# A change to a kernel

A Trainium2 kernel in raw Bass. Each change is traced through the code before it is run; then its result is given, and at the end why.

## The inputs

From the reference program:

~~~python
D_MODEL = 2048
BATCH = 1
SEQ = 128
DEPTH = 2
DEC_BATCH = 1
DEC_SEQ = 256
PAST_LEN = 128
GRID_W = 64
EXPAND = 2
E_MIX = EXPAND * D_MODEL
E_A = E_MIX // 2
E_B = E_MIX - E_A
HEAD_DIM = 128
N_HEADS_A = E_A // HEAD_DIM
NA_ROWS = 8
NA_COLS = 16
NA_QB = 16
NA_KS = NA_QB + NA_COLS
SHORT_CONV = 3
E_C = E_MIX
CONF_CONV = 31
N_EVEN = (DEPTH + 1) // 2
N_ODD = DEPTH // 2
ALPHA = (2.0 * DEPTH) ** 0.25
BETA = (8.0 * DEPTH) ** -0.25
LN_EPS = 1e-5
NEG_BIG = -1e30
kernel_name = "hybrid_natten_shortconv_conformer_dit_step"
_drawn_inputs = setup_inputs
def setup_inputs(seed: int = 0) -> dict:
    key = jax.random.key(seed)
    ks = jax.random.split(key, 24)
    f32 = jnp.float32
    nrm = lambda k, s: jax.random.normal(k, s, f32)
    return {
        "x_prompt": nrm(ks[0], (BATCH, SEQ, D_MODEL)),
        "x_sample": nrm(ks[1], (DEC_BATCH, DEC_SEQ, D_MODEL)),
        "cache_k": nrm(ks[2], (DEC_BATCH, N_EVEN, PAST_LEN, N_HEADS_A, HEAD_DIM)),
        "cache_v": nrm(ks[3], (DEC_BATCH, N_EVEN, PAST_LEN, N_HEADS_A, HEAD_DIM)),
        "c": nrm(ks[4], (DEC_BATCH, D_MODEL)),
        "c_ctx": nrm(ks[5], (D_MODEL,)),
        "w_ada": nrm(ks[6], (DEPTH, D_MODEL, 3 * D_MODEL)) * D_MODEL ** -0.5,
        "b_ada": nrm(ks[7], (DEPTH, 3 * D_MODEL)) * 0.01,
        "ln_g": 1.0 + 0.01 * nrm(ks[8], (DEPTH, D_MODEL)),
        "ln_b": 0.01 * nrm(ks[9], (DEPTH, D_MODEL)),
        "w_in_even": nrm(ks[10], (N_EVEN, D_MODEL, 4 * E_A + 4 * E_B)) * D_MODEL ** -0.5,
        "conv_short_w": nrm(ks[11], (N_EVEN, SHORT_CONV, E_B)) * SHORT_CONV ** -0.5,
        "rpb": 0.02 * nrm(ks[12], (N_EVEN, N_HEADS_A, 2 * NA_ROWS - 1, 2 * NA_COLS - 1)),
        "w_out_even": nrm(ks[13], (N_EVEN, E_MIX, D_MODEL)) * (E_MIX ** -0.5) * BETA,
        "w_in_odd": nrm(ks[14], (N_ODD, D_MODEL, 3 * E_C)) * D_MODEL ** -0.5,
        "conv_conf_w": nrm(ks[15], (N_ODD, CONF_CONV, E_C)) * CONF_CONV ** -0.5,
        "conv_conf_b": 0.01 * nrm(ks[16], (N_ODD, E_C)),
        "ln_conf_g": 1.0 + 0.01 * nrm(ks[17], (N_ODD, E_C)),
        "ln_conf_b": 0.01 * nrm(ks[18], (N_ODD, E_C)),
        "w_out_odd": nrm(ks[19], (N_ODD, E_C, D_MODEL)) * (E_C ** -0.5) * BETA,
    }
def setup_inputs(seed=0):
    import zlib
    import numpy as np
    out = dict(_drawn_inputs(seed))
    spreads = {}
    factors = {'cache_k': 4.48,
     'cache_v': 4.059,
     'b_ada': 5.251,
     'ln_g': 12.908,
     'ln_b': 12.911,
     'rpb': 200.0,
     'conv_conf_b': 23.292,
     'ln_conf_g': 200.0,
     'ln_conf_b': 200.0}
    for name, (base, spread) in spreads.items():
        noise = np.random.default_rng([zlib.crc32(name.encode()), seed]).standard_normal(out[name].shape)
        drawn = base * np.exp(spread * noise) if base else spread * noise
        out[name] = __import__('jax').numpy.asarray(drawn.astype(out[name].dtype))
    for name, factor in factors.items():
        out[name] = (out[name] * factor).astype(out[name].dtype)
    return out
~~~

## The kernel

This version passes the check below. Parts that the changes do not touch are left out, as marked.

~~~python
from contextlib import ExitStack
import concourse.bass as bass
from concourse import mybir
ALU = mybir.AluOpType
ACT = mybir.ActivationFunctionType
AX_X = mybir.AxisListType.X
F32 = mybir.dt.float32
F32R = mybir.dt.float32r
ds = bass.ds
P = 128
D = 2048
KD = D // P
TC, TL = 128, 256
T = TC + TL
E_MIX = 4096
KE = E_MIX // P
# ... lines 17 to 29 left out
RING = 4
# ... lines 31 to 38 left out
class Phase:
    def __init__(self, before, bodies, order, first=0):
        self.bodies, self.order = bodies, order
        self.kinds = [kind for kind, _, _ in order]
        self.weights = [(strip, part) for kind, strip, part in order if kind == "w"]
        self.maps = [(strip, part) for kind, strip, part in order if kind == "a"]
        self.nraw, self.nw, self.na = len(order), len(self.weights), len(self.maps)
        self.nstrips = len({strip for strip, _ in self.weights})
        self.parts = self.nw // self.nstrips if self.nw else 2
        self.raw0 = before.raw0 + before.nraw * before.bodies - first * self.nraw if before else 0
        self.w0 = before.w0 + before.nw * before.bodies - first * self.nw if before else 0
        self.a0 = before.a0 + before.na * before.bodies - first * self.na if before else 0
        self.strip0 = before.strip0 + before.nstrips * before.bodies - first * self.nstrips if before else 0
        self.pos = {kind: [r for r, k in enumerate(self.kinds) if k == kind] for kind in "wa"}
        assert self.raw0 % RING == self.w0 % RING == self.strip0 % RING == 0
        assert self.nraw % RING == self.nw % RING == self.nstrips % RING == 0
        assert len(set(self.kinds[-RING:])) == 1
    def raw(self, i, kind, k):
        n = len(self.pos[kind])
        r = self.pos[kind][k % n] + self.nraw * (k // n)
        return (self.raw0 + r) % RING, (self.raw0 + r) // RING + i * (self.nraw // RING)
    def w(self, i, k):
        return self.w0 + k + i * self.nw
# ... lines 62 to 68 left out
    def low(self, i, k):
        return k % 2, self.w0 // 2 + k // 2 + i * (self.nw // 2) + 1 + RING // 2
    def previous(self, r):
        if r >= RING:
            kind = self.kinds[r - RING]
            return kind, self.kinds[:r - RING].count(kind)
# ... lines 75 to 77 left out
GROUPS = KD // 4
# ... lines 79 to 91 left out
FIRST_PAIRS = [[(0, 0), (1, 0)], [(2, 0), (3, 0)], [(4, 0), (5, 0)], [(0, 1), (1, 1)], [(2, 1), (3, 1)], [(4, 1), (5, 1)]]
FIRST_PAIRS += PAIRS[6:]
FIRST = Phase(None, 1, [("w", s, q) for pair in FIRST_PAIRS for s, q in pair])
# ... lines 95 to 103 stand in the diff
_order = OUT_SLABS[:4]
for _m in range(4):
    _order = _order + [("a", 0, _m)] + OUT_SLABS[4 + 2 * _m:6 + 2 * _m]
# ... lines 107 to 117 left out
for _c in range(1, KE):
# ... lines 119 to 123 left out
while _gate < KE - 4:
# ... lines 125 to 127 left out
ODD = Phase(OUT0, 1, _order)
ODD_STRIP = {name: s for s, name in enumerate(ODD_STRIPS)}
ODD_LAST = [ODD.weights.index((s, 1)) for s in range(ODD.nstrips)]
PAIRS_ODD = ODD.nw // 2
NORM_FROM = ODD_TAIL // 2 + 5
NORM = {NORM_FROM + n: range(4 * n, 4 * n + 4) for n in range(KE // 4)}
SPLIT = {PAIRS_ODD - 2 + n: range(4 * n, 4 * n + 4) for n in range(KE // 4)}
def odd_ready(n):
    return [(s, name) for s, name in enumerate(ODD_STRIPS) if ODD_LAST[s] in (2 * n - 2, 2 * n - 1)]
OUT1 = Phase(ODD, 4, OUT_SLABS)
# ... lines 138 to 143 stand in the diff
EVEN_SECTIONS = [2, 1, 0, 3, 5, 6, 4, 7]
V_, K_, Q_, GA_, CG_, XIN_, BG_, GB_ = range(8)
ADDED = {}
# ... lines 147 to 150 left out
CALLS = (POOLED, KE - 2)
# ... lines 152 to 166 left out
def program(nc, xT, w_ada, w_in_even, w_out_even, w_in_odd, w_out_odd, params, ln_rows, conf_w, rpb,
            cache_k, cache_v, mask, ident, y, new_k, new_v):
    ctx = ExitStack()
    with ctx:
        sb = lambda name, shape, dt=F32: nc.alloc_sbuf_tensor(name, [P] + shape, dt)
        sem = lambda name: ctx.enter_context(nc.semaphore(name))
# ... lines 173 to 178 left out
        at, _ = arena("input_or_high", KE * T * 4)
        h_hi = placed("h_hi", [KD, T], F32R, at)
        h_lo = placed("h_lo", [KD, T], F32R, at + KD * T * 4)
        o_hi = placed("o_hi", [KE, T], F32R, at)
        at, _ = arena("mixed", KE * T * 4)
        o = placed("o", [KE, T], F32, at)
        o_lo = placed("o_lo", [KE, T], F32R, at)
        maps = [placed(f"map{m}", [2, CHUNK], F32, at + m * 8 * CHUNK) for m in range(MAP_RING)]
        raw = [sb(f"raw{s}", [SLAB_K, P]) for s in range(RING)]
        raw_flat = [r[:].rearrange("p t n -> p (t n)") for r in raw]
# ... lines 189 to 245 left out
        cw = scratch("cw", [KE, TAPS])
# ... lines 247 to 255 left out
        gate_rows = placed("gate_rows", [2, D], F32, rows_at)
        g_row = placed("g_row", [D], F32, rows_at + 2 * D * 4)
        b_row = placed("b_row", [D], F32, rows_at + 3 * D * 4)
        at = rows_at + 4 * D * 4
        chunk_stats = scratch("chunk_stats", [TILES, OUT1.bodies * 6])
        tile_mean_var = scratch("tile_mean_var", [TILES, 2])
        deviation, rstd_tile, shift_tile = (scratch(n, [TILES]) for n in ("deviation", "rstd_tile", "shift_tile"))
        eps, eps_root = scratch("eps", [1]), scratch("eps_root", [1])
        gate_turned = scratch("gate_turned", [P])
        bank = [nc.alloc_psum_tensor(f"bank{b}", [P, 512], F32) for b in range(8)]
        STRIP = bank[0:4]
        B_V, B_S0, B_S1, B_MISC = 4, 5, 6, 7
        acc = [bank[b][:, 0:PADW - 2 * HALO] for b in (B_V, B_MISC)]
        mean_bank, rstd_bank = bank[B_V][:, 0:T], bank[B_MISC][:, 0:T]
# ... lines 270 to 276 stand in the diff
            return FIRST_SLOTS[k] if ph is FIRST and k < FIRST.nw else ph.w(0, k) % RING
        def strip_of(ph, s):
# ... lines 279 to 284 stand in the diff
            return row[:, i * WIDE:(i + 1) * WIDE].rearrange("p (a b) -> p a b", b=P)
        def par_of(name):
            a, b = PARAMS[name]
# ... lines 288 to 293 left out
        lo_ready = [sem("lo_ready_even"), sem("lo_ready_odd")]
# ... lines 295 to 297 left out
        x_landed = [sem(f"x_landed{j}") for j in range(GROUPS)]
# ... lines 299 to 303 left out
        gates_stored, gates_landed = [sem(f"gates_stored{e}") for e in range(2)], [sem(f"gates_landed{e}") for e in range(4)]
# ... lines 305 to 313 left out
        head_done, context_found = sem("head_done"), sem("context_found")
        k_top, q_top, cache_top, cache_split = (sem(n) for n in ("k_top", "q_top", "cache_top", "cache_split"))
        skewed, bias_landed, cache_landed, bias_ready = (
            sem(n) for n in ("skewed", "bias_landed", "cache_landed", "bias_ready"))
        x_tiles_ready, x_turned = sem("x_tiles_ready"), sem("x_turned")
        gate_spread, gate_copied = sem("gate_spread"), sem("gate_copied")
        gate_known, gate_stored, gate_rows_landed, g_row_landed, b_row_landed = (
            sem(n) for n in ("gate_known", "gate_stored", "gate_rows_landed", "g_row_landed", "b_row_landed"))
        tile_done, tile_gated, chunk_ready, chunk_counted, chunk_weighted = (
            sem(n) for n in ("tile_done", "tile_gated", "chunk_ready", "chunk_counted", "chunk_weighted"))
        var_known, deviation_known, shift_known, shifted, scaled_out = (
            sem(n) for n in ("var_known", "deviation_known", "shift_known", "shifted", "scaled_out"))
        b_kept = sem("b_kept")
        applied, weighted_last, applied_last = (sem(n) for n in ("applied", "weighted_last", "applied_last"))
        eps_ready, rstd_tile_ready = sem("eps_ready"), sem("rstd_tile_ready")
        kv_stored, kt_free, y_stored = sem("kv_stored"), sem("kt_free"), sem("y_stored")
# ... lines 330 to 337 left out
        inv_var_ready, rstd_ready = sem("inv_var_ready"), sem("rstd_ready")
        sums_ready, mean_col_ready, mean_spread, rstd_spread = (
            sem(n) for n in ("sums_ready", "mean_col_ready", "mean_spread", "rstd_spread"))
        un_ready, us_ready, mixed_ready = (sem(n) for n in ("un_ready", "us_ready", "mixed_ready"))
# ... lines 342 to 344 left out
        def low_half(eng, ph, i, k):
# ... lines 346 to 348 left out
            eng.tensor_tensor(w_lo[mine][:], raw[slot][:], w_hi[mine][:].bitcast(F32), ALU.subtract)\
               .then_inc(lo_ready[k % 2], 1)
        block = ctx.enter_context(nc.Block())
        @block.sync
        def _(sp):
            sp.dma_start(par[:], params).then_inc(params_landed, 16)
            sp.dma_start(eyes[:], ident).then_inc(eye_landed, 16)
            for e in range(2):
                sp.sem_inc(lo_ready[e], RING // 2)
            sp.sem_inc(ada_used, RING)
            def load(ph, i, r, src):
                slot = (ph.raw0 + r) % RING
                kind, k = ph.previous(r)
                if kind == "w":
                    odd, value = ph.low(i, k)
                    sp.wait_ge(lo_ready[odd], value)
# ... lines 365 to 367 left out
                sp.dma_start(raw_flat[slot][:, 0:src.shape[1]], src).then_inc(raw_landed[slot], 16)
            def slab_of(ph, r, slabs, strip):
                return slabs[ds(strip, 1), ph.order[r][2]].rearrange("s p f -> (s p) f")
            def map_of(ph, r, chunk):
                return w_ada[ds(chunk, 1), ph.order[r][2]].rearrange("c p f -> (c p) f")
            def load_even(i, r, ph=EVEN):
                kind, s, _ = ph.order[r]
                if kind == "w":
                    load(ph, i, r, slab_of(ph, r, w_in_even, i + EVEN_SECTIONS[s] * KD))
                else:
                    load(ph, i, r, map_of(ph, r, i - 1 + 2 * GROUPS))
# ... lines 379 to 384 left out
            for n in range(len(MAPS)):
                load_map(n)
                if n in X_WITH_MAPS:
                    j = X_WITH_MAPS[n]
                    sp.dma_start(x[:, 4 * j:4 * j + 4, :], xT[:, 4 * j:4 * j + 4, :]).then_inc(x_landed[j], 16)
                for r in LOAD_WITH_MAPS.get(n, ()):
                    load_even(0, r, FIRST)
            for r in range(RAW_IN_START, FIRST.nraw):
                load_even(0, r, FIRST)
# ... lines 394 to 396 left out
            for i in range(OUT0.bodies):
                for r, (kind, s, q) in enumerate(OUT0.order):
                    if kind == "w":
                        load(OUT0, i, r, slab_of(OUT0, r, w_out_even, i * 4 + s))
                    else:
                        part_q, t = divmod(4 * i + q, 2)
                        load(OUT0, i, r, w_ada[2 * GROUPS + LATE_CHUNK, part_q][:, t * CHUNK:(t + 1) * CHUNK])
            for i in range(ODD.bodies):
                for r, (_, s, _) in enumerate(ODD.order):
                    kind, c = ODD_STRIPS[s]
                    load(ODD, i, r, slab_of(ODD, r, w_in_odd, c + "abg".index(kind) * KE))
            with sp.Fori(0, OUT1.bodies) as i:
                for r in range(OUT1.nraw):
                    load(OUT1, i, r, w_out_odd[ds(i, 1), r].rearrange("s p f -> (s p) f"))
            for n in range(TILES):
                for i in range(OUT1.bodies):
                    if i < BY_DVE[n]:
                        sp.wait_ge(applied, sum(BY_DVE[:n]) + i + 1)
# ... lines 415 to 421 stand in the diff
        def _(pe):
            for b in range(RING):
                pe.sem_inc(bank_free[b], 1)
            pe.sem_inc(mod_ready, 1)
            def slab(ph, i, k, hi, lo, blocks_ready=None, t0=0, t1=SLAB_K):
                s, q = ph.weights[k]
                b, value = ph.bank(i, s)
                out = (strip_of(ph, s) if ph is FIRST else STRIP[b])[:, 0:T]
                slot = slot_of(ph, k)
                odd, ready = ph.low(i, k)
                if t0 == 0:
                    if q == 0 and not (ph is FIRST and s in (CG_, XIN_)):
                        pe.wait_ge(bank_free[b], value)
                    pe.wait_ge(lo_ready[odd], ready)
# ... lines 436 to 466 left out
            def ahead(k, t0, t1):
                slab(FIRST, 0, k, h_hi, h_lo, (h_ready, 0), t0, t1)
            for j in range(TURNS):
                for q in range(0, PARTS, 2):
# ... lines 471 to 473 left out
                    for k, t in WITH_MAPS.get((j, q), ()):
# ... lines 475 to 550 left out
            def tile_step(i, k, half, n):
                c = 2 * k + half
                out, slot = bank[TILE_BANKS[i % 2][n]], OUT1.w(0, k) % RING
                high, low = (w[slot][:].rearrange("p t n -> p (t n)")[:, half * WIDE:(half + 1) * WIDE] for w in (w_hi, w_lo))
# ... lines 555 to 558 left out
            def tile_projection():
                for i in range(OUT1.bodies):
                    if i == 0:
                        for b in TILE_BANKS[0]:
                            pe.wait_ge(bank_free[b], OUT1.bank(0, b)[1])
                    elif i == 1:
                        pe.wait_ge(bank_free[3], OUT1.bank(0, 3)[1])
# ... lines 566 to 568 left out
                    for k in range(BY_TILE if last else OUT1.nw):
                        odd, ready = OUT1.low(i, k)
                        pe.wait_ge(lo_ready[odd], ready)
                        for half in range(2):
                            if i == 0:
                                pe.wait_ge(osplit_ready, KE + 2 * k + half + 1)
# ... lines 575 to 579 left out
                for n in range(TILES):
                    for k in range(BY_TILE, OUT1.nw):
                        if not n:
                            odd, ready = OUT1.low(OUT1.bodies - 1, k)
                            pe.wait_ge(lo_ready[odd], ready)
# ... lines 585 to 596 left out
            def token_moments(call, src, count):
# ... lines 598 to 608 left out
                pe.wait_ge(rstd_ready, call + 1)
# ... lines 610 to 629 left out
            for t in range(HIGH_FIRST):
                pe.wait_ge(top_ready, KD + t + 1)
                for k in range(3):
                    if not t:
                        odd, ready = ODD.low(0, k)
                        pe.wait_ge(bank_free[ODD.bank(0, k)[0]], ODD.bank(0, k)[1])
                        pe.wait_ge(lo_ready[odd], ready)
# ... lines 637 to 645 left out
            for k in range(6, ODD.nw):
# ... lines 647 to 652 left out
                if k == 2 * (KD + 4) + 1:
                    pe.wait_ge(gate_known, 1)
# ... lines 655 to 657 left out
                if k == ODD_TAIL + 6:
                    gathered(1)
                    last_blocks(1, o, (KE - 2, KE - 1), KE, u_ready, 0)
            tile_projection()
        @block.scalar
        def _(act):
            act.sem_inc(slab_used, RING)
            def split_high(ph, i, pair):
                for k in (2 * pair, 2 * pair + 1):
                    high_half(ph, i, k)
            def high_half(ph, i, k):
                slot, turn = ph.raw(i, "w", k)
                mine = slot_of(ph, k)
                act.wait_ge(raw_landed[slot], 16 * (turn + 1))
                if ph is not FIRST or k >= FIRST.nw:
                    act.wait_ge(slab_used, ph.w(i, k) + 1)
                elif k >= AHEAD:
                    act.wait_ge(slab_used, RING + k - AHEAD + 1)
                act.activation(w_hi[mine][:], raw[slot][:], ACT.Copy).then_inc(hi_ready, 1)
            act.wait_ge(params_landed, 16)
# ... lines 678 to 687 stand in the diff
                act.activation(sgb[:], STRIP[GB_ % RING][:, 0:T], ACT.Silu).then_inc(bank_free[GB_ % RING], 1)
            def even_head(i, first):
                ph = FIRST if first else EVEN
# ... lines 691 to 697 left out
                if first:
                    high_half(FIRST, 0, 12)
# ... lines 700 to 711 left out
                if first:
                    high_half(FIRST, 0, 13)
# ... lines 714 to 717 left out
                if first:
                    split_high(FIRST, 0, 7)
# ... lines 720 to 732 left out
                split_high(FIRST if first else EVEN, i, 8)
# ... lines 734 to 746 left out
            def out_projection(ph):
# ... lines 748 to 751 left out
                for i in range(ph.bodies):
                    for pair in range(8):
                        split_high(ph, i, pair + 1)
                        if i == 0:
                            for k in TOP_STEPS.get(pair, ()):
                                advance(k)
                        for t in ADDED.get((i, pair), ()):
# ... lines 759 to 764 stand in the diff
                        if i == 0 and not pair:
                            for s, (_, c) in odd_ready(PAIRS_ODD):
                                gate_out(s, c)
                        if not (i == OUT1.bodies - 1 and pair == 7):
# ... lines 769 to 781 stand in the diff
                    act.wait_ge(var_known, n + 1)
                    act.activation(deviation[:, n:n + 1], tile_mean_var[:, n, 1:2], ACT.Sqrt, bias=eps[:])\
                       .then_inc(deviation_known, 1)
                    act.wait_ge(shift_known, n + 1)
                    for i in range(BY_DVE[n], OUT1.bodies):
                        chunk = tile_chunk(i, n)
                        act.activation(chunk, chunk, ACT.Identity, bias=shift_tile[:, n:n + 1],
                                       scale=rstd_tile[:, n:n + 1]).then_inc(scaled_out, 1)
# ... lines 790 to 794 left out
            def root(call, to, inverse):
                act.wait_ge(inv_var_ready, call + 1)
                act.activation(to, inverse, ACT.Sqrt).then_inc(rstd_ready, 1)
# ... lines 798 to 803 left out
            for t in range(KD):
# ... lines 805 to 809 left out
                if t in (10, 11):
                    high_half(ODD, 0, t - 6)
            for e in range(2):
                act.sem_inc(gates_stored[e], 16)
            def gate_out(s, c):
                act.wait_ge(slab_used, ODD.used(0, s))
                act.wait_ge(gates_stored[c % 2], 16 * (c // 2 + 1))
# ... lines 817 to 819 left out
                act.dma_start(gates[c], sg[c % 2][:]).then_inc(gates_stored[c % 2], 16)
# ... lines 821 to 826 left out
            def gate_in(k):
                if k >= 4:
                    act.wait_ge(mixed_ready, k - 3)
                act.wait_ge(gates_stored[k % 2], 16 * (k // 2 + 2))
                act.dma_start(lg[k % 4][:], gates[k]).then_inc(gates_landed[k % 4], 16)
            def odd_step(n):
                for k in SPLIT.get(n, ()):
                    act.wait_ge(mixed_ready, k + 1)
                    if k == 0:
                        act.wait_ge(slab_used, ODD.w(0, ODD.nw - 5) + 1 + RING)
                    if k == KD // 2:
                        act.wait_ge(slab_used, OUT1.w0 + RING)
                    act.activation(o_hi[:, k, :], o[:, k, :], ACT.Copy).then_inc(osplit_top, 1)
                for k in NORM.get(n, ()):
# ... lines 841 to 843 left out
                    if 4 <= k + 2 < KE:
                        gate_in(k + 2)
            for n in range(PAIRS_ODD):
                for s, (kind, c) in odd_ready(n):
                    if kind == "g":
                        gate_out(s, c)
                    elif kind == "b":
# ... lines 851 to 857 left out
                    act.activation(x[:, n - 5, :], bank[B_S0][:, 0:T], ACT.Copy, scale=ALPHA).then_inc(x_turned, 1)
                if n == KD + 5:
# ... lines 860 to 866 stand in the diff
                        square_of(1, 0, o, u_ready, 0)
                        square_of(1, 1, o, u_ready, 0)
                    elif kind == "b" and c > 3:
                        square_of(1, c - 2, o, u_ready, 0)
                if n == ODD_TAIL // 2 + 2:
                    square_of(1, KE - 2, o, u_ready, 0)
                if n == ODD_TAIL // 2 + 3:
                    square_of(1, KE - 1, o, u_ready, 0)
                if n == NORM_FROM - 1:
# ... lines 876 to 887 stand in the diff
        def _(dve):
            steps = Steps()
# ... lines 890 to 899 left out
            def modulate(layer, t):
                if t >= 2:
                    dve.wait_ge(h_ready, layer * KD + t - 1)
                for c, (a, b) in enumerate(((0, TC), (TC, T))):
                    ins = dve.tensor_scalar(full[t % 2][:, a:b], x[:, t, a:b],
                                            mod[:, 3 * layer + 1, t, c:c + 1], mod[:, 3 * layer, t, c:c + 1],
                                            ALU.mult, ALU.add)
# ... lines 907 to 914 left out
            def ada_bias(sections):
# ... lines 916 to 918 left out
                for s in range(a, b):
                    bs = par_of("b_ada")[:, s * KD:(s + 1) * KD].rearrange("p (t c) -> p t c", c=1)\
                        .to_broadcast([P, KD, 2])
                    step(dve.tensor_tensor(mod[:, s, :, :], mod[:, s, :, :], bs, ALU.add))
                for s in range(a, b):
                    if s % 3 == 1:
                        step(dve.tensor_scalar(mod[:, s, :, :], mod[:, s, :, :], 1.0, None, ALU.add))
# ... lines 926 to 932 left out
            def finish(j):
                dve.wait_ge(turned, j + 1)
                for a in range(2):
# ... lines 936 to 938 left out
                    ins = dve.scalar_tensor_tensor(mod[:, a, 2 * j:2 * j + 2, :], got, float(a), bb, ALU.add, ALU.add)
# ... lines 940 to 948 left out
            def even_head(i, first, folded_before):
# ... lines 950 to 954 left out
                def map_ahead():
# ... lines 956 to 958 left out
                    for t in range(2):
                        for c in range(2):
                            w, by = raw_flat[slot][:, t * CHUNK:(t + 1) * CHUNK], cond[:, 2 * k + t, c:c + 1]
# ... lines 962 to 964 left out
                            else:
                                ins = dve.scalar_tensor_tensor(to, w, by, to, ALU.mult, ALU.add)
# ... lines 967 to 970 left out
                def strip_ahead(n):
                    for h in range(2):
                        low_half(dve, FIRST if first else EVEN, i, 2 * n + 2 + h)
                        if not first and BESIDE[n] > h:
                            map_ahead()
# ... lines 976 to 985 stand in the diff
                    low_out(i, Q_, q_hi, q_lo, q_top)
                    cache_low(i)
                    turn_values(i, FIRST)
                    low_half(dve, FIRST, 0, 13)
# ... lines 990 to 1000 left out
                xin = strip_of(FIRST if first else EVEN, XIN_)
                dve.wait_ge(slab_used, (FIRST if first else EVEN).used(i, XIN_))
# ... lines 1003 to 1009 left out
                for qt, b in ((0, B_S0), (1, B_S1)):
                    at0 = qt * 3 * P
                    dve.scalar_tensor_tensor(prob[:, at0:at0 + TL], bank[b][:, 0:TL], SCALE, bias[:, qt, :],
                                             ALU.mult, ALU.add)
# ... lines 1014 to 1021 left out
                for tap in range(3):
                    wt = par_of("short_w")[:, ds(i + tap * KD, 1)]
                    for a, b, z in ((0, TC, 0), (TC, T, 1)):
# ... lines 1025 to 1027 left out
                        else:
                            ins = dve.scalar_tensor_tensor(dst, src, wt, dst, ALU.mult, ALU.add)
# ... lines 1030 to 1036 left out
            def low_out(i, s, high, low, done):
                dve.wait_ge(done, i + 1)
                dve.tensor_tensor(low[:, 0:TL], STRIP[s % RING][:, TC:T], high[:, 0:TL].bitcast(F32), ALU.subtract)\
# ... lines 1040 to 1088 left out
            def split_mixed(layer, k):
                dve.wait_ge(osplit_top, layer * KE + k + 1)
# ... lines 1091 to 1164 left out
            def sum_late():
# ... lines 1166 to 1172 left out
                dve.sem_inc(gate_known, 1)
# ... lines 1174 to 1179 left out
            def moments(call, width, mean=None):
# ... lines 1181 to 1186 left out
                dve.wait_ge(square_used, BEFORE[call] + (KE if call == 1 else KD))
                step(dve.scalar_tensor_tensor(rstd[:], bank[B_S0][:, 0:T], 1.0 / width, rstd[:], ALU.mult, ALU.subtract))
                dve.reciprocal(rstd[:], rstd[:]).then_inc(inv_var_ready, 1)
            def token_moments(call):
                dve.wait_ge(sums_ready, call // 2 + 1)
                dve.tensor_scalar(mean_col, bank[B_S1][:, T:T + 3], 1.0 / D, None, ALU.mult).then_inc(mean_col_ready, 1)
# ... lines 1193 to 1205 left out
            def normalise_input():
# ... lines 1207 to 1209 left out
                for t in range(KD):
# ... lines 1211 to 1218 left out
                    dve.tensor_scalar(made[t % 3][:, 0:TC], x[:, t, 0:TC], mod_next[:, 0, t, 0:1],
                                      mod_next[:, 1, t, 0:1], ALU.mult, ALU.add).then_inc(context_ready, 1)
# ... lines 1221 to 1224 left out
                    if t == 12:
                        odd, ready = ODD.low(0, 2)
                        dve.wait_ge(lo_ready[odd], ready)
                        low_half(dve, ODD, 0, 4)
                input_low(1, KD - 1)
            def tile_projection():
                def gated(i, n):
                    if i < OUT1.bodies - 1 and n == TILES - 1:
                        dve.wait_ge(slab_used, OUT1.w(i, OUT1.nw - 1) + 1 + RING)
# ... lines 1234 to 1236 left out
                    dve.tensor_tensor(made_tile, made_tile, gate_rows[:, min(n, 1), i * WIDE:(i + 1) * WIDE], ALU.mult)\
                       .then_inc(tile_gated, 1)
                    dve.wait_ge(tile_gated, TILES * i + n + 1)
                    chunk = tile_chunk(i, n)
                    dve.tensor_tensor(chunk, chunk, made_tile.rearrange("p (a b) -> p a b", b=P), ALU.add)\
                       .then_inc(chunk_ready, 1)
                    dve.wait_ge(chunk_ready, TILES * i + n + 1)
                    dve.bn_stats(chunk_stats[:, n, 6 * i:6 * i + 6], chunk).then_inc(chunk_counted, 1)
                def normalised(n):
                    dve.wait_ge(chunk_counted, TILES * (OUT1.bodies - 1) + n + 1)
                    dve.bn_aggr(tile_mean_var[:, n, :], chunk_stats[:, n, :]).then_inc(var_known, 1)
                    dve.wait_ge(deviation_known, n + 1)
                    dve.reciprocal(rstd_tile[:, n:n + 1], deviation[:, n:n + 1]).then_inc(rstd_tile_ready, 1)
                    dve.wait_ge(rstd_tile_ready, n + 1)
                    dve.scalar_tensor_tensor(shift_tile[:, n:n + 1], tile_mean_var[:, n, 0:1], -1.0,
                                             rstd_tile[:, n:n + 1], ALU.mult, ALU.mult).then_inc(shift_known, 1)
                    dve.wait_ge(shift_known, n + 1)
                    before = sum(BY_DVE[:n])
                    for i in range(BY_DVE[n]):
                        if i == 2:
                            dve.wait_ge(applied, before + 1)
                        dve.scalar_tensor_tensor(bank[SHIFT_BANKS[i]][:], g_row[:, i * WIDE:(i + 1) * WIDE],
                                                 shift_tile[:, n:n + 1], bank[B_BANKS[i]][:],
                                                 ALU.mult, ALU.add).then_inc(shifted, 1)
# ... lines 1261 to 1264 left out
                def weighted_shift(n, i):
                    before = sum(BY_DVE[:n])
                    dve.wait_ge(shifted, before + i + 1)
                    if i < 2:
                        dve.wait_ge(chunk_weighted, TILES * i + n + 1)
# ... lines 1270 to 1276 stand in the diff
                        if not (i == OUT1.bodies - 1 and pair == 7):
                            split_low(OUT1, i, pair + 1)
# ... lines 1279 to 1286 stand in the diff
                            if pair == 3:
                                dve.wait_ge(b_row_landed, 16)
# ... lines 1289 to 1294 stand in the diff
            out_projection(OUT0)
            dve.wait_ge(kv_stored, 32 * HEADS)
            for e in range(2):
# ... lines 1298 to 1304 left out
            def conv_tap(e, c, tap):
# ... lines 1306 to 1308 left out
                if tap == 0:
                    ins = dve.tensor_scalar(a, src, wt, par_of("conf_b")[:, ds(c, 1)], ALU.mult, ALU.add)
                elif tap == 1:
# ... lines 1312 to 1314 left out
                elif tap < TAPS - 1:
                    ins = dve.scalar_tensor_tensor(a, src, wt, a, ALU.mult, ALU.add)
# ... lines 1317 to 1320 left out
                for a0, b0, z in ((0, TC, 0), (TC, T, HALO)):
                    ins = dve.scalar_tensor_tensor(to[:, a0:b0], src[:, a0 + z:b0 + z], wt, a[:, a0 + z:b0 + z],
                                                   ALU.mult, ALU.add)
                step(ins)
                for a0, b0, z in ((0, TC, 0), (TC, T, HALO)):
                    ins = dve.tensor_tensor(to[:, a0:b0], to[:, a0:b0], acc[1][:, a0 + z:b0 + z], ALU.add)
# ... lines 1327 to 1339 left out
            for c in range(KE):
# ... lines 1341 to 1351 left out
            dve.wait_ge(rstd_ready, 2)
            odd, ready = ODD.low(0, 2 * NORM_FROM)
            dve.wait_ge(lo_ready[odd], ready)
# ... lines 1355 to 1359 left out
        def _(pool):
# ... lines 1361 to 1375 left out
            def bias_of(i):
# ... lines 1377 to 1382 left out
                pool.tensor_tensor(bias[:], bias[:], msk[:], ALU.add).then_inc(bias_ready, 1)
            def fold_partials(i):
                pool.wait_ge(ada_used, EVEN.a(i, PARTS - 1) + 1 + RING)
                pool.sem_inc(fold_go, 1)
                for n, half in enumerate((64, 32)):
                    pool.dma_start(part[0:half], part[half:2 * half], accum_op=ALU.add).then_inc(part_folded, 16)
# ... lines 1389 to 1416 left out
            def add_with_square(call, t, src, ready, count):
                pool.wait_ge(ready, count + t + 1)
                pool.wait_ge(total_ready, CLEARED[call] + t)
                pool.tensor_tensor(total[:], total[:], src[:, t, :], ALU.add).then_inc(total_ready, 1)
                pool.wait_ge(squared, BEFORE[call] + t + 1)
                pool.wait_ge(energy_ready, CLEARED[call] + t)
                pool.tensor_tensor(energy[:], energy[:], square[t % 2][:], ALU.add).then_inc(energy_ready, 1)
# ... lines 1424 to 1431 left out
            def odd_step(n):
                for k in NORM.get(n, ()):
                    pool.wait_ge(gates_landed[k % 4], 16 * (k // 4 + 1))
                    pool.wait_ge(us_ready, k + 1)
                    pool.tensor_tensor(o[:, k, :], o[:, k, :], lg[k % 4][:], ALU.mult).then_inc(mixed_ready, 1)
            def out_projection(ph):
                def body(i):
                    for pair in range(8):
# ... lines 1440 to 1442 left out
                        for t in ADDED.get((i, pair), ()):
# ... lines 1444 to 1449 left out
                clear_sums(0, D)
                for i in range(ph.bodies):
                    body(i)
            def tile_projection():
                def weighted(i, n, done, count):
                    chunk = tile_chunk(i, n)
                    pool.tensor_tensor(chunk, chunk, row_chunk(g_row, i), ALU.mult).then_inc(done, 1)
                    pool.wait_ge(done, count)
                for i in range(OUT1.bodies):
                    for pair in range(8):
                        if not (i == OUT1.bodies - 1 and pair == 7):
                            low_half(pool, OUT1, i, 2 * pair + 3)
# ... lines 1462 to 1481 stand in the diff
            pool.wait_ge(lo_ready[odd], ready)
            low_half(pool, ODD, 0, 2)
# ... lines 1484 to 1490 left out
            odd, ready = ODD.low(0, 4)
            pool.wait_ge(lo_ready[odd], ready)
            for n in range(2, PAIRS_ODD):
# ... lines 1494 to 1496 left out
                for s, (kind, c) in odd_ready(n):
                    if kind == "b" and c == 3:
# ... lines 1499 to 1501 left out
                    elif kind == "b" and c > 3:
# ... lines 1503 to 1506 left out
TOP_STEPS = {0: range(15, 18), 1: range(18, 22), 2: range(22, 26), 3: range(26, 29), 4: range(29, KE)}
LOW_STEPS = {0: range(8, 13), 1: range(13, 18), 2: range(18, 22), 3: range(22, 26), 4: range(26, 29), 5: range(29, KE)}
# ... lines 1509 to 1518 left out
_INS = ["xT", "w_ada", "w_in_even", "w_out_even", "w_in_odd", "w_out_odd", "params", "ln_rows", "conf_w", "rpb",
        "cache_k", "cache_v", "mask", "ident"]
_OUTS = [("y", (T, D)), ("new_k", (HEADS, P, TC)), ("new_v", (1, 1, TC, HEADS, P))]
# ... lines 1522 to 1546 left out
    which = np.arange(P)[:, None] % 32 == np.arange(2)[None, :]
# ... lines 1548 to 1568 left out
~~~

## The check

Each version is built for the chip and then run in the instruction-level simulator with its race detector on. The run must end, and the outputs must be finite and agree with the reference within bounds. A version can fail by a data race, a semaphore race, a deadlock, NaN or inf, wrong values, a read of memory that it has not written, or a refusal by the build. The simulator fills memory that was never written with NaN and refuses most reads of bytes that still belong to an earlier tile.

## Change 1, to the kernel above

~~~diff
--- before.py
+++ after.py
@@ -95,9 +95,9 @@
 FIRST_SLOTS = list(range(AHEAD)) * 2 + list(range(RING))
 EVEN = Phase(FIRST, HEADS, _order, first=1)
 TOP_FREE = EVEN.w(HEADS - 1, 2 * 7 - 1) + 1 + RING
-LOAD_WITH_MAPS = {5: (0,), 7: (1,), 9: (2,), 11: (3,), 19: (4,), 21: (5,), 37: (6,), 39: (7,), 41: (8,), 43: (9,),
+LOAD_WITH_MAPS = {7: (0,), 8: (1,), 9: (2,), 11: (3,), 19: (4,), 21: (5,), 37: (6,), 39: (7,), 41: (8,), 43: (9,),
                   48: (10,), 50: (11,)}
-X_WITH_MAPS = {3 + 16 * j: j for j in range(GROUPS)}
+X_WITH_MAPS = {7 + 16 * j: j for j in range(GROUPS)}
 RAW_IN_START = 12
 OUT_SLABS = [("w", s, q) for q in range(4) for s in range(4)]
 LATE_CHUNK = HEADS - 1
@@ -138,6 +138,8 @@
 TILES = T // P
 WIDE = 4 * P
 TILE_BANKS = ((0, 1, 2), (3, 5, 6))
+ROWS_IN = {(0, 3): [("gate", 0)], (1, 0): [("g", 0)], (1, 2): [("gate", 1)], (1, 6): [("g", 1)], (2, 2): [("gate", 2)],
+           (2, 4): [("b", 0)], (2, 6): [("g", 2)], (3, 1): [("gate", 3)], (3, 3): [("g", 3)]}
 B_BANKS, SHIFT_BANKS = (0, 1, 2), (4, 7, 4)
 BY_TILE = OUT1.nw - RING
 BY_DVE = (2, 2, 3)
@@ -270,7 +272,7 @@
         made = [bank[b][:, 0:T] for b in (B_V, B_MISC, 3)]
         skew = nc.dram_tensor("skew", (HEADS, N_DR, GRID_W, SKEW_W), F32, kind="Internal").ap()
         gates = nc.dram_tensor("gates", (KE, P, T), F32, kind="Internal").ap()
-        gate_line = nc.dram_tensor("gate_line", (2 * KD, P), F32, kind="Internal").ap()
+        gate_line = nc.dram_tensor("gate_line", (2, D), F32, kind="Internal").ap()
         window = skew.rearrange("h r q c -> h r (q c)")[:, :, GRID_W - 1:GRID_W - 1 + GRID_W * (SKEW_W - 1)]\
             .rearrange("h r (q c) -> h q r c", q=GRID_W)[:, :, :, 0:GRID_W]
         def slot_of(ph, k):
@@ -279,6 +281,11 @@
             return bank[{CG_: B_V, XIN_: B_MISC}[s]] if ph is FIRST and s in (CG_, XIN_) else STRIP[s % RING]
         def tile_chunk(i, n):
             return x[:, 4 * i:4 * i + 4, n * P:(n + 1) * P]
+        def result(n, i):
+            if not n:
+                return tile_chunk(i, n)
+            m = (n - 1) * OUT1.bodies + i
+            return raw_flat[m // 2][:, m % 2 * WIDE:(m % 2 + 1) * WIDE].rearrange("p (a b) -> p a b", b=P)
         def pooled(n, i):
             return n * OUT1.bodies - sum(BY_DVE[:n]) + i - BY_DVE[n]
         def row_chunk(row, i):
@@ -415,7 +422,7 @@
                     else:
                         sp.wait_ge(applied_last, pooled(n, i) + 1)
                     sp.dma_start(y[n * P:(n + 1) * P, i * WIDE:(i + 1) * WIDE].rearrange("p (a b) -> p a b", b=P),
-                                 tile_chunk(i, n)).then_inc(y_stored, 16)
+                                 result(n, i)).then_inc(y_stored, 16)
             sp.wait_ge(y_stored, 16 * TILES * OUT1.bodies)
             sp.wait_ge(kv_stored, 32 * HEADS)
         @block.tensor
@@ -678,10 +685,11 @@
             act.wait_ge(cond_cleared, 1)
             act.activation(cond[:, :, 0:2], par_of("cond").rearrange("p (t c) -> p t c", c=2),
                            ACT.Silu).then_inc(cond_ready, 1)
+            high_half(FIRST, 0, 0)
             for t in range(KD):
                 act.wait_ge(full_ready, t + 1)
                 act.activation(h_hi[:, t, :], full[t % 2][:], ACT.Copy).then_inc(top_ready, 1)
-                for k in {1: range(0, 4), 3: range(4, 6), 7: range(6, 7), 9: range(7, 12)}.get(t, ()):
+                for k in {1: range(1, 4), 3: range(4, 6), 7: range(6, 7), 9: range(7, 12)}.get(t, ()):
                     high_half(FIRST, 0, k)
             def last_gate(i):
                 act.wait_ge(slab_used, EVEN.used(i, GB_))
@@ -759,6 +767,22 @@
                             square_of(0, t, x, z_ready, 0)
                             if t == KD - 2:
                                 act.activation(rstd[:, T - 1:T], ones[:, 0:1], ACT.Sqrt)
+            def row_in(row, n):
+                part_n = slice(n * WIDE, (n + 1) * WIDE)
+                if row == "gate":
+                    if not n:
+                        act.wait_ge(rstd_ready, 2)
+                        act.wait_ge(gate_stored, 32)
+                    act.dma_start(gate_rows[:, :, part_n], gate_line[:, part_n].rearrange("(o c) d -> o c d", o=1)
+                                  .partition_broadcast(P)).then_inc(gate_rows_landed, 16)
+                elif row == "g":
+                    if not n:
+                        for e in range(2):
+                            act.wait_ge(gates_stored[e], 16 * (KE // 2 + 1))
+                    act.dma_start(g_row[:, part_n], ln_rows[0:1, part_n].partition_broadcast(P)).then_inc(g_row_landed, 16)
+                else:
+                    act.wait_ge(mixed_ready, KE)
+                    act.dma_start(b_row[:], ln_rows[1:2, :].partition_broadcast(P)).then_inc(b_row_landed, 16)
             def tile_projection():
                 for i in range(OUT1.bodies):
                     for pair in range(8):
@@ -769,13 +793,8 @@
                             split_high(OUT1, i, pair + 1)
                         if i == 0:
                             odd_step(PAIRS_ODD + pair)
-                            if pair == 3:
-                                for e in range(2):
-                                    act.wait_ge(gates_stored[e], 16 * (KE // 2 + 1))
-                                act.dma_start(g_row[:], ln_rows[0:1, :].partition_broadcast(P)).then_inc(g_row_landed, 16)
-                            if pair == 7:
-                                act.wait_ge(mixed_ready, KE)
-                                act.dma_start(b_row[:], ln_rows[1:2, :].partition_broadcast(P)).then_inc(b_row_landed, 16)
+                        for row, n in ROWS_IN.get((i, pair), ()):
+                            row_in(row, n)
                 act.wait_ge(eps_ready, 1)
                 act.activation(eps_root[:], eps[:], ACT.Sqrt)
                 for n in range(TILES):
@@ -860,7 +879,9 @@
                     act.wait_ge(gate_spread, 1)
                     act.activation(gate_turned[:], bank[B_S0][:, 0:P], ACT.Copy).then_inc(gate_copied, 1)
                     act.wait_ge(gate_copied, 1)
-                    act.dma_start(gate_line, gate_turned[6 * KD:8 * KD, :]).then_inc(gate_stored, 16)
+                    for c in range(2):
+                        act.dma_start(gate_line[c].rearrange("(t p) -> t p", p=P), gate_turned[6 * KD + c:8 * KD:2, :])\
+                           .then_inc(gate_stored, 16)
                 for s, (kind, c) in odd_ready(n):
                     if kind == "b" and c == 3:
                         act.wait_ge(pivot_applied, 1)
@@ -876,12 +897,6 @@
                     for k in range(4):
                         gate_in(k)
                     root(1, rstd_bank, rstd[:])
-                    act.wait_ge(rstd_ready, 2)
-                    act.wait_ge(gate_stored, 16)
-                    for c in range(2):
-                        act.dma_start(gate_rows[:, c, :].rearrange("p (t q) -> p t q", q=P),
-                                      gate_line.rearrange("(o t c) q -> o c t q", o=1, c=2)[:, c].partition_broadcast(P))\
-                           .then_inc(gate_rows_landed, 16)
                 odd_step(n)
             tile_projection()
         @block.vector
@@ -976,10 +991,10 @@
                 if first:
                     for j in range(TURNS):
                         row_out(j)
-                        for k in {4: (6,), 5: (10,)}.get(j, ()):
+                        for k in {0: (0,), 4: (6,), 5: (10,)}.get(j, ()):
                             low_half(dve, FIRST, 0, k)
                         finish(j)
-                        for k in {0: (0, 1, 2, 3), 1: (4, 5), 4: (7, 8, 9), 5: (11,)}.get(j, ()):
+                        for k in {0: (1, 2, 3), 1: (4, 5), 4: (7, 8, 9), 5: (11,)}.get(j, ()):
                             low_half(dve, FIRST, 0, k)
                     low_half(dve, FIRST, 0, 12)
                     low_out(i, K_, k_hi, k_lo, k_top)
@@ -1270,7 +1285,7 @@
                     else:
                         dve.wait_ge(chunk_weighted, 2 * TILES + 1)
                     chunk = tile_chunk(i, n)
-                    dve.scalar_tensor_tensor(chunk, chunk, rstd_tile[:, n:n + 1], bank[SHIFT_BANKS[i]][:]
+                    dve.scalar_tensor_tensor(result(n, i), chunk, rstd_tile[:, n:n + 1], bank[SHIFT_BANKS[i]][:]
                                              .rearrange("p (a b) -> p a b", b=P), ALU.mult, ALU.add).then_inc(applied, 1)
                 for i in range(OUT1.bodies):
                     for pair in range(8):
@@ -1279,8 +1294,8 @@
                         if i == 0:
                             odd_step(PAIRS_ODD + pair)
                         elif pair < TILES:
-                            if i == 1 and not pair:
-                                dve.wait_ge(gate_rows_landed, 32)
+                            if not pair:
+                                dve.wait_ge(gate_rows_landed, 16 * i)
                                 dve.wait_ge(x_turned, KD)
                             gated(i - 1, pair)
                         elif i == OUT1.bodies - 1 and pair < 6:
@@ -1289,6 +1304,10 @@
                             b = pair - 3
                             dve.tensor_copy(bank[B_BANKS[b]][:], b_row[:, b * WIDE:(b + 1) * WIDE]).then_inc(b_kept, 1)
                 dve.wait_ge(b_kept, 3)
+                for odd in range(2):
+                    dve.wait_ge(lo_ready[odd], OUT1.low(OUT1.bodies - 1, OUT1.nw - 2 + odd)[1])
+                dve.wait_ge(gate_rows_landed, 16 * OUT1.bodies)
+                dve.wait_ge(g_row_landed, 16 * OUT1.bodies)
                 for n in range(TILES):
                     gated(OUT1.bodies - 1, n)
                     normalised(n)
@@ -1462,20 +1481,23 @@
                         if i == 0:
                             odd_step(PAIRS_ODD + pair)
                         elif 2 <= pair < 2 + TILES:
-                            if i == 1 and pair == 2:
-                                pool.wait_ge(g_row_landed, 16)
+                            if pair == 2:
+                                pool.wait_ge(g_row_landed, 16 * i)
                             n = pair - 2
                             if i - 1 < BY_DVE[n]:
                                 pool.wait_ge(chunk_counted, TILES * (i - 1) + n + 1)
                                 weighted(i - 1, n, chunk_weighted, min(TILES * (i - 1) + n, 2 * TILES) + 1)
+                for odd in range(2):
+                    pool.wait_ge(lo_ready[odd], OUT1.low(OUT1.bodies - 1, OUT1.nw - 2 + odd)[1])
                 pool.wait_ge(b_row_landed, 16)
+                pool.wait_ge(g_row_landed, 16 * OUT1.bodies)
                 for n in range(TILES):
                     for i in range(BY_DVE[n], OUT1.bodies):
                         done = pooled(n, i) + 1
                         pool.wait_ge(scaled_out, done)
                         weighted(i, n, weighted_last, done)
                         chunk = tile_chunk(i, n)
-                        pool.tensor_tensor(chunk, chunk, row_chunk(b_row, i), ALU.add).then_inc(applied_last, 1)
+                        pool.tensor_tensor(result(n, i), chunk, row_chunk(b_row, i), ALU.add).then_inc(applied_last, 1)
             out_projection(OUT0)
             pool.dma_start(cw[:], conf_w).then_inc(conf_w_landed, 16)
             odd, ready = ODD.low(0, 0)
~~~

### Trace

1. Hunks in order.
   - Load tables: `LOAD_WITH_MAPS` moves slabs 0 and 1 from maps 5 and 7 to maps 7 and 8. `X_WITH_MAPS` goes from 3+16j to 7+16j. These touch `raw` slots, `raw_landed` and `x_landed`.
   - `ROWS_IN` is new: nine row loads.
   - `gate_line` becomes DRAM (2, D).
   - `result(n, i)` is new: `x` for n=0, otherwise halves of `raw_flat[0..3]`.
   - The sync y store reads `result`.
   - Scalar: `high_half(FIRST,0,0)` is hoisted ahead of the `h_hi` loop.
   - Scalar: `row_in` is added and the old row loads go.
   - Scalar: `gate_line` is stored by two DMAs, and the old `gate_rows` loads go.
   - Vector: `low_half` of k=0 moves before `finish(0)`.
   - Vector: `applied` output goes to `result`; row waits become per chunk; `lo_ready` waits are added.
   - Pool: row waits become per chunk, `lo_ready` waits are added, and output goes to `result`.

2. Load tables. GROUPS = KD//4 = 4, so x groups go at maps 7, 23, 39, 55. If fewer than 56 maps existed, group 3 would never load. The table names maps 48 and 50. `MAPS` is left out; with PARTS = 8 turns of KD//2, a map list over several groups is plausible, and 3+48 = 51 was needed before. `part_q` with `2 * GROUPS` chunks gives 8 early chunks and PARTS parts each, so 64 maps if PARTS is 8 (`divmod(4*i+q, 2)` for i, q up to 3 gives part 0..7). The early maps number 8*8 = 64, so 55 is inside.

3. Slab order. Values remain ascending: 7:0, 8:1, 9:2, 11:3, 19:4. Slabs 0..3 use empty raw slots, so `previous` returns None and nothing waits. Slab 4 (map 19) waits on the low half of slab 0, index `ph.low(0,0)` = (0, 0+0+0+1+2 = 3). `lo_ready[0]` starts at RING//2 = 2, so value 3 needs the first even low half.

4. Does loading x later, or moving k=0, create a cycle? Sync issues map n with a ring wait on consumption of earlier maps. Maps live in `mixed` with `MAP_RING` slots, separate from `raw`. Vector consumes nothing of the maps in the printed lines; TensorE does, at `for j in range(TURNS)`. Sync needs low half 0 before issuing slab 4 after map 19. Vector does low half 0 after `row_out(0)` and before `finish(0)`. `row_out(0)` presumably follows turn 0's map matmuls, one turn being 8 maps (0..7). Previously it came after `finish(0)`, which waits on `turned >= 1`. The new place is earlier and can only release sooner.

5. Low half 0 needs `hi_ready`. The wait sits in omitted lines of `low_half`; its value must be a count of high halves. Scalar now does `high_half(FIRST,0,0)` first, before t=0; the rest 1..3 follow t=1. High halves run in k order 0, 1, 2, 3, ... still. Low halves run 0; 1, 2, 3; 4, 5; 6; 7, 8, 9; 10; 11: unchanged in order. `lo_ready[0]` and `[1]` increments keep k order.

6. Does scalar's hoisted high half block a producer? It waits `raw_landed[0] >= 16`, slab 0 being issued after map 7. Sync needs maps 0..7 admitted. With MAP_RING unknown, maps beyond the ring need TensorE consumption, which needs `cond_ready`; that activation precedes `high_half` on scalar. TensorE's loop for turn 0 may need more from scalar before map 7: the omitted lines hold that, but `row_out` is on vector. `h_hi` t=0 needs `full_ready`, which needs `finish` of turns for modulation, hence after turn 0 or later, so it does not feed maps 0..7. Slot: `slot_of(FIRST,0)` = 0, and k < AHEAD needs no `slab_used`. The `w_hi[0]` write is first. No cycle appears.

7. PE use of slab 0: `pe.wait_ge(lo_ready[odd], ready)` unchanged. `w_lo` and `w_hi` for k=0 are private buffers. `finish(j)` uses `turned`; PE's turn depends on `row_out`, which precedes low half 0. Low half 0 needs only scalar's high half 0, so no cycle with `turned`.

8. `gate_line` contents. Old: rows `gate_turned[6*KD : 8*KD]` = 96..127, 32 partitions, with row 2t+c. The old load `"(o t c) q -> o c t q"` confirms t outer, c inner. New: for c, `gate_turned[96+c:128:2, :]` is 16 partitions, step 2, by 128. Destination `gate_line[c]` of 2048 as (t p), 16x128. Row c holds t*128+p, matching the old layout of `gate_rows`. For c=1, partitions 97..127 give 16. The SBUF side steps dim 0 by two rows; this is a DMA, and the partition is dim 0. The Trainium skill on SBUF confines the illegal-step rule to compute engines; for DMA its rule is that only the leading dim moves partitions, which holds here.

9. Is the source ready? `act.wait_ge(gate_copied, 1)` precedes both. Both DMAs write disjoint DRAM rows. `gate_stored` reaches 32, and `row_in` waits for exactly 32, the full total, so two DMAs sharing the semaphore do no harm.

10. `gate_rows` load: destination `gate_rows[:, :, part_n]` is [P, 2, 512]. Source `gate_line[:, part]` is [2, 512], rearranged `(o c) d -> o c d` to [1, 2, 512], partition-broadcast to [P, 2, 512]. Shapes agree with the old form, whose source also carried a leading o=1. `g_row[:, part_n]` [P,512] takes `ln_rows[0:1, part_n]` broadcast; the shape matches the old full form.

11. Can `row_in` overwrite live storage? `gate_rows` sits at `rows_at`, `g_row` after 2*D*4 = 16384 bytes, `b_row` after 24576; the storage under `rows_at` is an arena in omitted lines. Old gate load waited `rstd_ready >= 2` and `gate_stored`; the new gate 0 at (0,3) does the same. Old g load waited `gates_stored[e] >= 16*(16+1)` = 272; new g 0 at (1,0) does too. Old b waited `mixed_ready >= 32`; so does the new one. Gate chunks 1..3 and g chunks 1..3 come later on the same queue, after those waits were passed, so the guards persist. Each row's guard is at least as strong.

12. Does scalar pass these in time? Gate 0 is needed by vector at i=1, pair 0: `gate_rows_landed >= 16*1`. Scalar issues it at (0,3). g 0 at (1,0) is needed by pool at (1,2): `16*i` = 16. Gate 1 at (1,2) for vector (2,0): 32. g 1 at (1,6) for pool (2,2): 32. Gate 2 at (2,2) for vector (3,0): 48. g 2 at (2,6) for pool (3,2): 48. Gate 3 (3,1) and g 3 (3,3) for the tail: 64. Scalar's waits before each: `split_high` at (i,pair) needs `slab_used`, which needs PE, which needs `lo_ready` from vector and pool.

13. Does a cycle arise through the issue points? For scalar to reach (1,0) row_in, it does split_high(OUT1,1,1), k = 2,3 of body 1, needing slabs used through body 0 k=14,15. PE body 0 is gated by `lo_ready` of body 0, from vector and pool, and by `bank_free` and `osplit_ready`. Vector at (1,0) performs its split_low, then waits 16 for gate 0, issued at (0,3): fine. At (1,2) scalar needs body 1 k=6,7, so PE must use body 1 k=2,3; those lows are done at pair 0 in vector and pool, before the gated/weighted waits. `gated(0,0)` then waits for PE body 0 tiles. Pool at (1,2) waits `g_row_landed` from (1,0), earlier. Vector (2,0) needs gate 1 issued at (1,2), earlier. Every issue precedes its consumer by at least two pairs. The `DMA` landing needs only landing.

14. Do the shared-semaphore DMAs mislead? Gate chunks share `gate_rows_landed`, with up to two in flight: chunk 0 (0,3) and chunk 1 (1,2). Wait >= 16 could be met by a mix of increments of chunk 0 and chunk 1 if both were in flight. Skill DMA page: two DMAs in flight sharing one semaphore can satisfy the wait early; one semaphore per in-flight slot. Is chunk 1's issue ordered after the wait on, or landing of, chunk 0? The order is followed in step 15.

15. Scalar at (1,2) first runs `split_high(OUT1, 1, 3)`, k = 6 and 7. It waits `slab_used >= w(1,6)+1`; with the RING preset this means slab 2 used, and slab 3 for k=7. Slab 2's low half is vector's at pair 0, since `split_low(OUT1, i, pair + 1)` stands before the gate wait. Slab 3's low half is pool's (`2 * pair + 3` at pair 0). Reload of those raw slots waits on the same low halves. Vector's first low half after its wait is k=4, which scalar needs only for k=8, at pair 3. So nothing printed puts the issue of gate chunk 1 after vector's `wait_ge(gate_rows_landed, 16)`. PE's lines 566-568 and 575-579 are left out, and could add an edge.

16. The same trace for the others. Gate 2 at (2,2) against the wait of 32 at (2,0): again unordered. Gate 3 at (3,1) against 48 at (3,0): unordered. g 1 at (1,6) needs k=14, 15, so low 11, which pool does at pair 4 after its wait at pair 2: ordered. g 3 at (3,3) needs k=9, so low 5, pool's pair 1, before its wait at pair 2: unordered. For `x_landed{j}` per group, `gates_landed[k % 4]` and `raw_landed[slot]` the kernel keeps one transfer per semaphore before a wait.

17. `result`. m runs 0..7 for n = 1, 2, with slots 0..3 and halves of 512 out of 1024 floats. The raw slots' last readers are high and low halves of body 3, k=12..15. The added waits take `lo_ready` for k=14 and k=15, vector's and pool's last; each low half follows its high half by `hi_ready`, so both reads are done. Loads into raw have ended. The y store waits `applied` or `applied_last`. Vector and pool write disjoint halves, and engine and memory are legal.

18. Tail waits: vector waits for pool's low 15 at (3,6); pool gets there after `chunk_counted` of body 2, made by vector at pairs 0..2. No cycle. `g_row_landed >= 64` and `gate_rows_landed >= 64` match four loads each. `b_row` at (2,4) precedes vector's wait in body 3.

19. Weighing. Values, shapes, space and deadlock close. The raw reuse closes by the `lo_ready` waits. What remains open is partial waits on `gate_rows_landed` (first at 16) with a second transfer to the same semaphore possibly already issued, so different increments can meet the wait. FIFO completion on one queue would save it, which the skill's DMA page denies. The forecast is a semaphore race, with real doubt because the omitted PE lines may order the issue.

Verdict before the run: it fails with a semaphore race (chance of passing: 47 in 100).

### Result

The version failed with a semaphore race.

~~~text
SemaphoreRace: Activation (I-12579) increments semaphore 176:gate_rows_landed from 16 to 32 and is not ordered after DVE (I-16638)'s wait for it >= 16, which can be met by Activation (I-12517) (incremented it to 16) and also by this update: on hardware the wait may pass after either.
~~~

## Trying a fix

Steps 14 and 15 found it: Activation I-12517 is gate chunk 0 (0 to 16), I-12579 gate chunk 1 (16 to 32), and DVE I-16638 the wait for 16 at body 1, pair 0. Step 16 gives the same slip for later gate chunks and g chunk 3.

~~~diff
--- before.py
+++ after.py
@@ -774,4 +774,6 @@
                         act.wait_ge(rstd_ready, 2)
                         act.wait_ge(gate_stored, 32)
+                    else:
+                        act.wait_ge(gate_rows_landed, 16 * n)
                     act.dma_start(gate_rows[:, :, part_n], gate_line[:, part_n].rearrange("(o c) d -> o c d", o=1)
                                   .partition_broadcast(P)).then_inc(gate_rows_landed, 16)
@@ -780,4 +782,6 @@
                         for e in range(2):
                             act.wait_ge(gates_stored[e], 16 * (KE // 2 + 1))
+                    else:
+                        act.wait_ge(g_row_landed, 16 * n)
                     act.dma_start(g_row[:, part_n], ln_rows[0:1, part_n].partition_broadcast(P)).then_inc(g_row_landed, 16)
                 else:
~~~

Chunk n is now issued only after all 16 * n increments of earlier chunks have landed, so its increment is ordered after those that any partial wait counted. Totals stay 64 and no semaphore is added. The scalar engine waits only for its own earlier transfers, so no cycle forms. The remaining risk is a second fault, hidden by this stop, in the reuse of raw or in the moved loads. Chance of passing: 86 in 100.

The patched version passed the check.

The run confirms that the two added waits end the race and close no cycle; the patched version was not run on a chip. It cures the fault in `gate_rows_landed`; the `g_row_landed` hunk was not tested alone, and its waits before g 1 and g 2 likely add order that was already there. The patch gives up overlap between chunks of one row where the code still allowed it, and Activation waits if an earlier chunk has not landed.

## Why change 1 failed

The message reports an update that could also meet a wait and is not ordered after it. Such an update is safe when it is ordered after the wait, or after the increments that the wait counted; here neither held. The Trainium skill's page on DMA gives the reason: a DMA's 16 increments come from engines that finish independently. Before the change DVE waited for the full 32 of `gate_rows_landed`, and `g_row` was one load. A chip could multiply by gate columns not yet landed if both loads overlap; their distance in time makes that unlikely.

The trace in hindsight. The forecast of the verdict was right. Steps 14 and 15 decided it: the shared `gate_rows_landed`, then the count from k = 6, 7 back to slabs 2 and 3. Step 3 is loose: `previous` cannot return a bare None for slabs 0 to 3, since `kind, k = ph.previous(r)` unpacks a pair, and its last lines are left out. Step 7 calls the buffers of k = 0 private, but `FIRST_SLOTS` gives slot 0 to later slabs as well; the verdict did not rest on it. The result settles step 15's doubt: the left-out TensorE lines add no saving edge for chunk 1. Step 16's later cases, gate 2, gate 3 and g 3, are not named by the message; g 3 rests on k = 9 needing low 5 from Pool's pair 1, before its wait at pair 2. The patched version closes them too, by waiting for the earlier chunks before each issue. Step 2 rested on a guess about `MAPS`, step 6 partly on left-out TensorE lines, and step 17 on a slab width not printed.

To carry over. When one DMA load is split into chunks that share a semaphore and a consumer waits for part of the total, check that each later chunk's issue is ordered after the earlier wait or after the increments it counts; otherwise wait for the earlier chunks before issuing the next, or give each chunk its own semaphore.
